# A change to a kernel

A Trainium2 kernel in raw Bass. Each change is traced through the code before it is run; then its result is given, and at the end why.

## The inputs

From the reference program:

~~~python
D_MODEL = 2048
BATCH = 1
SEQ = 512
DEPTH = 2
D_MIX = D_MODEL
MLA_HEADS = 6
QK_NOPE = 128
QK_ROPE = 64
QK_HEAD = QK_NOPE + QK_ROPE
V_HEAD = 128
Q_LORA = 512
KV_LORA = 256
MLA_WIDTH = MLA_HEADS * V_HEAD
ROPE_THETA = 10000.0
Q_BLOCK = 128
CONV_WIDTH = 512
CONV_K = 31
SSD_HEADS = 12
SSD_HEAD_DIM = 64
SSD_WIDTH = SSD_HEADS * SSD_HEAD_DIM
SSD_GROUPS = 2
SSD_STATE = 128
SSD_CONV_K = 4
SSD_CHUNK = 128
SSD_XBC = SSD_WIDTH + 2 * SSD_GROUPS * SSD_STATE
NORM_EPS = 1e-6
LN_EPS = 1e-5
IN_SPLITS = (Q_LORA, KV_LORA, QK_ROPE, MLA_WIDTH,
             2 * CONV_WIDTH, CONV_WIDTH,
             SSD_WIDTH, SSD_XBC, SSD_HEADS)
D_IN_PROJ = sum(IN_SPLITS)
kernel_name = 'hybrid_mla_conformer_ssd_parallel'
_drawn_inputs = setup_inputs
def setup_inputs(seed: int = 0) -> dict:
    key = jax.random.key(seed)
    ks = jax.random.split(key, 24)
    f32 = jnp.float32
    def nrm(k, shape, fan_in):
        return jax.random.normal(k, shape, f32) * (fan_in ** -0.5)
    def gain(k, shape):
        return 1.0 + 0.02 * jax.random.normal(k, shape, f32)
    def small(k, shape):
        return 0.02 * jax.random.normal(k, shape, f32)
    dt0 = jnp.exp(jax.random.uniform(ks[17], (DEPTH, SSD_HEADS), f32, math.log(1e-3), math.log(1e-1)))
    return {
        'x': jax.random.normal(ks[0], (BATCH, SEQ, D_MODEL), f32),
        'norm_g': gain(ks[1], (DEPTH, D_MODEL)),
        'w_in': nrm(ks[2], (DEPTH, D_MODEL, D_IN_PROJ), D_MODEL),
        'q_a_norm': gain(ks[3], (DEPTH, Q_LORA)),
        'w_q_b': nrm(ks[4], (DEPTH, Q_LORA, MLA_HEADS * QK_HEAD), Q_LORA),
        'kv_a_norm': gain(ks[5], (DEPTH, KV_LORA)),
        'w_kv_b': nrm(ks[6], (DEPTH, KV_LORA, MLA_HEADS * (QK_NOPE + V_HEAD)), KV_LORA),
        'q_norm': gain(ks[7], (DEPTH, QK_HEAD)),
        'k_norm': gain(ks[8], (DEPTH, QK_HEAD)),
        'conv_dw_w': nrm(ks[9], (DEPTH, CONV_K, CONV_WIDTH), CONV_K),
        'conv_dw_b': small(ks[10], (DEPTH, CONV_WIDTH)),
        'conv_ln_g': gain(ks[11], (DEPTH, CONV_WIDTH)),
        'conv_ln_b': small(ks[12], (DEPTH, CONV_WIDTH)),
        'conv_pw_w': nrm(ks[13], (DEPTH, CONV_WIDTH, CONV_WIDTH), CONV_WIDTH),
        'ssd_conv_w': nrm(ks[14], (DEPTH, SSD_CONV_K, SSD_XBC), SSD_CONV_K),
        'ssd_conv_b': small(ks[15], (DEPTH, SSD_XBC)),
        'ssd_dt_bias': dt0 + jnp.log(-jnp.expm1(-dt0)),
        'ssd_A_log': jnp.log(jax.random.uniform(ks[18], (DEPTH, SSD_HEADS), f32, 1.0, 16.0)),
        'ssd_D': gain(ks[19], (DEPTH, SSD_HEADS)),
        'ssd_norm_g': gain(ks[20], (DEPTH, SSD_WIDTH)),
        'w_out': nrm(ks[21], (DEPTH, D_MIX, D_MODEL), D_MIX),
    }
def setup_inputs(seed=0):
    import zlib
    import numpy as np
    out = dict(_drawn_inputs(seed))
    spreads = {}
    factors = {'q_a_norm': 8.0,
     'kv_a_norm': 8.0,
     'q_norm': 8.0,
     'k_norm': 8.0,
     'conv_dw_b': 6.513,
     'conv_ln_g': 8.0,
     'conv_ln_b': 8.0,
     'ssd_conv_b': 2.691,
     'ssd_D': 7.408,
     'ssd_norm_g': 3.996}
    for name, (base, spread) in spreads.items():
        noise = np.random.default_rng([zlib.crc32(name.encode()), seed]).standard_normal(out[name].shape)
        drawn = base * np.exp(spread * noise) if base else spread * noise
        out[name] = __import__('jax').numpy.asarray(drawn.astype(out[name].dtype))
    for name, factor in factors.items():
        out[name] = (out[name] * factor).astype(out[name].dtype)
    return out
~~~

## The kernel

This version passes the check below. Parts that the changes do not touch are left out, as marked.

~~~python
from contextlib import ExitStack
import math
import numpy as np
import concourse.bass as bass
from concourse import mybir
F32 = mybir.dt.float32
F32R = mybir.dt.float32r
ALU = mybir.AluOpType
ACT = mybir.ActivationFunctionType
AX_X = mybir.AxisListType.X
P = 128
D_MODEL, SEQ, DEPTH = 2048, 512, 2
HEADS, NOPE, ROPE, VDIM = 6, 128, 64, 128
QK_HEAD = NOPE + ROPE
Q_LORA, KV_LORA = 512, 256
CONV_WIDTH, CONV_K = 512, 31
SSD_HEADS, SSD_P, SSD_N, SSD_K = 12, 64, 128, 4
SSD_WIDTH = SSD_HEADS * SSD_P
NORM_EPS, LN_EPS = 1e-6, 1e-5
ROPE_THETA = 10000.0
KX = D_MODEL // P
NT = SEQ // P
GH = SSD_HEADS // 2
SCALE = 1.0 / math.sqrt(QK_HEAD)
_OFF = dict(zip(("cq", "ckv", "kpe", "gmla", "uconv", "gconv", "z", "xbc", "dt"),
# ... lines 26 to 40 left out
TILES = tiles_in()
XBC_CHANNELS = [3 * g + i if i < 3 else 6 + 2 * (i - 3) + g for g in range(2) for i in range(5)]
def hooks():
    h = {}
    def put(u, *task):
        h.setdefault(u, []).append(task)
    put(0, "rx")
    put(8, "cq_sum")
    put(12, "ckv_sum")
    put(13, "v", 0)
    put(14, "v", 1)
    put(15, "kd_turn")
    put(17, "acs")
    put(19, "acs_turn")
    for p in range(3):
        put(16 + 4 * p, "proj", p)
        put(18 + 4 * p, "head_sum", p)
    for u in range(28, 54):
        put(u, "attend", u - 28)
    for s in range(8):
        put(54 + 2 * s, "ssd_a", s)
        put(56 + 2 * s, "ssd_b", s)
    for u in range(56, 70, 2):
        h[u].sort(reverse=True)
    put(71, "ln_mean")
    put(74, "ln_var")
    for f in range(4):
        put(77 + f, "pw", f)
    return h
def steps():
    s, units, hk = [], [], hooks()
    def unit(*what):
        units.append(what)
        return len(units) - 1
    for j in range(len(TILES)):
        for half in range(2):
            s.append(("in", (j, half), [unit("in", j, half)]))
            for name, *args in hk.get(2 * j + half, []):
                own = []
                if name == "v":
                    own = [unit("v", args[0])]
                if name == "proj":
                    own = [unit("qn", args[0]), unit("qrkn", args[0])]
                if name == "pw":
                    own = [unit("pw", args[0])]
                s.append((name, tuple(args), own))
    s.append(("ssd_sum", (), []))
    for f in range(KX):
        for half in range(2):
            s.append(("out", (f, half), [unit("out", f, half)]))
    return s, units
STEPS, UNITS = steps()
def finished_in_attention(j):
    return TILES[j][0] == "xbc" and j <= 25
def tile_columns(j):
    return sum(n for _, n in TILES[j][2])
def unit_width(what):
    if what[0] == "in":
        return 8 * tile_columns(what[1])
    return {"v": 2 * 3 * VDIM, "qn": 1024, "qrkn": 1024, "pw": 4 * P, "out": 1024}[what[0]]
WIDTHS = [unit_width(w) for w in UNITS]
STARTS = np.cumsum([0] + [P * w for w in WIDTHS]).tolist()
NU = len(UNITS)
TILE_UNIT = [UNITS.index(("in", j, 1)) for j in range(len(TILES))] + [UNITS.index(("out", f, 1)) for f in range(KX)]
STAGE, RING = 2, 3
assert NU % STAGE == 0 and NU % RING == 0
PARAM_COLS = {}
# ... lines 108 to 113 left out
NPAR = _at
ACT_CHAIN, DVE_CHAIN = 32, 358
NCONST = 2 * SEQ + 3 * P
class Signal:
    def __init__(self, nc, ctx, name, per_layer, credit=0):
        self.name, self.per_layer, self.credit, self.made = name, per_layer, credit, 0
        self.sem = ctx.enter_context(nc.semaphore(name))
    def at(self, layer, n):
        return layer * self.per_layer + (self.credit + n)
    def next(self, layer):
        self.made += 1
        return self.at(layer, self.made)
def hybrid_kernel(nc, x, weights, params, consts, out, acs_rows):
    ctx = ExitStack()
    with ctx:
# ... lines 129 to 131 left out
        def region(size):
            at = used[0]
            used[0] += size + (-size) % 32
            assert used[0] <= nc.sbuf_usable_end, used[0]
            return at
        def sb(name, shape, dt=F32, at=None):
            size = 4 * int(np.prod(shape[1:]))
            return nc.alloc_sbuf_tensor_at(name, shape, dt, offset=region(size) if at is None else at)
        def ps(name):
            return ctx.enter_context(nc.psum_tensor(name, [P, SEQ], F32))
        hhi = sb("hhi", [P, KX, SEQ], F32R)
        hlo = sb("hlo", [P, KX, SEQ], F32R)
        at_xg = region(4 * KX * SEQ)
        xg = sb("xg", [P, KX, SEQ], F32, at_xg)
# ... lines 146 to 150 left out
        cos, sin = const[:, 0:SEQ], const[:, SEQ:2 * SEQ]
# ... lines 152 to 158 left out
        rcq = sb("rcq", [P, SEQ])
        rckv = sb("rckv", [P, SEQ])
        temp = sb("temp", [P, SEQ])
        temp2 = sb("temp2", [P, SEQ])
# ... lines 163 to 167 left out
        PADC = CONV_K - 1
# ... lines 169 to 182 left out
        QK = [[qk[p][:, i, :] for i in range(6)] for p in range(2)]
# ... lines 184 to 188 left out
        kr2 = sb("kr2", [P, SEQ])
        sqkp = sb("sqkp", [P, SEQ])
        e0 = region(8192)
        sqh = sb("sqh", [P, 4, SEQ], F32, e0)
# ... lines 193 to 201 left out
        sqz, csum = kr2, sqkp
# ... lines 203 to 208 left out
        S = [ps("S0"), ps("S1")]
        T = [ps("T0"), ps("T1")]
        M, O = ps("M"), ps("O")
        def par(name, i=0, n=1):
            at = PARAM_COLS[name][0] + i
            return pv[:, at:at + n]
        def sig(name, per_layer, credit=0):
            return Signal(nc, ctx, name, per_layer, credit)
        first_set, first_sq, first_added, pool_go = (ctx.enter_context(nc.semaphore(n))
# ... lines 218 to 228 left out
        unit_used = sig("unit_used", NU, credit=RING)
# ... lines 230 to 233 left out
        h_hi = sig("h_hi", 2 * KX)
        h_lo = sig("h_lo", 2 * KX)
# ... lines 236 to 263 left out
        head_sum = sig("head_sum", 12)
# ... lines 265 to 292 left out
        pw_taken = sig("pw_taken", 4)
        ssd_sq = sig("ssd_sq", 1)
        ssd_sum = sig("ssd_sum", 1)
        ssd_r = sig("ssd_r", 1)
        branch_ready = sig("branch_ready", 6)
# ... lines 298 to 320 left out
        def _(pool):
            pool.sem_inc(x_free.sem, 1)
            def go():
                pool.sem_inc(pool_go, 1)
            for i in range(8):
                pool.wait_ge(unit_used.sem, unit_used.at(0, 1 + i))
                go()
                pool.dma_start(out[:, 2 * i * SEQ:(2 * i + 2) * SEQ],
                               x[:, 2 * i * SEQ:(2 * i + 2) * SEQ]).then_inc(out_copied.sem, 16)
                pool.wait_ge(out_copied.sem, 16 * (i + 1))
            with pool.Fori(0, DEPTH) as layer:
                for name, args, own in STEPS:
# ... lines 333 to 337 left out
                    if name == "ssd_a":
# ... lines 339 to 346 left out
                        pool.dma_start(acsb[:, :, :].rearrange("p h l -> p (h l)"),
                                                      rows.to_broadcast([P, GH * P])).then_inc(acsb_loaded.sem, 16)
                    if name == "out" and args[1] == 0:
                        f = args[0]
                        if f == 0:
                            pool.wait_ge(ssd_taken.sem, ssd_taken.at(layer, 8))
                        if f >= 2:
                            pool.wait_ge(acc_taken.sem, acc_taken.at(layer, len(TILES) + f - 1))
                        go()
                        pool.dma_start(xr[f % 2][:, :], out[:, f * SEQ:(f + 1) * SEQ]).then_inc(res_loaded[f % 2].sem, 16)
                        if f >= 1:
                            pool.wait_ge(x_ready.sem, x_ready.at(layer, f))
                            go()
                            pool.dma_start(out[:, (f - 1) * SEQ:f * SEQ], xg[:, f - 1, :]).then_inc(x_stored.sem, 16)
                pool.wait_ge(x_ready.sem, x_ready.at(layer, KX))
                go()
                pool.dma_start(out[:, (KX - 1) * SEQ:KX * SEQ], xg[:, KX - 1, :]).then_inc(x_stored.sem, 16)
                pool.wait_ge(x_stored.sem, x_stored.at(layer, 16 * KX))
                pool.sem_inc(x_free.sem, 1)
        @block.tensor
        def _(pe):
            def three(out, a, b, c, d, start, stop):
                nc.tensor.matmul(out, a, c, start=start, stop=False)
                nc.tensor.matmul(out, a, d, start=False, stop=False)
                return nc.tensor.matmul(out, b, c, start=False, stop=stop)
            def full(out, a, b, start=True, stop=True):
                return nc.tensor.matmul(out, a, b, start=start, stop=stop)
            def w(u, at, n):
                return whi[u % RING][:, at:at + n], wlo[u % RING][:, at:at + n]
            pe.sem_inc(unit_used.sem, RING)
            pe.wait_ge(const_loaded.sem, 16)
            with pe.Fori(0, DEPTH) as layer:
                def total(signal, parts, bank):
                    last = None
                    for i, part in enumerate(parts):
                        last = full(bank[:, :], ones[:, :], part, i == 0, i == len(parts) - 1)
                    last.then_inc(signal.sem, 1)
                for name, args, own in STEPS:
                    for u in own:
                        pe.wait_ge(lo_done.sem, lo_done.at(layer, u + 1))
                    if name == "in":
# ... lines 388 to 391 left out
                        for k8 in range(8):
                            k = 8 * half + k8
                            if j == 0:
                                pe.wait_ge(h_lo.sem, h_lo.at(layer, k + 1))
                            last = three(acc[j % 2][0:m, :], *w(u, k8 * m, m), hhi[:, k, :], hlo[:, k, :],
                                         k == 0, k == KX - 1)
                        last.then_inc(unit_used.sem, 1)
                    elif name == "rx":
                        pe.wait_ge(sqx_ready.sem, sqx_ready.at(layer, 0))
# ... lines 401 to 425 left out
                    elif name == "v":
# ... lines 427 to 430 left out
                        for t in range(NT):
# ... lines 432 to 438 left out
                            if t < NT - 1:
                                last.then_inc(v_done.sem, 1)
                        last.then_inc(unit_used.sem, 1)
                    elif name == "proj":
                        p = args[0]
# ... lines 444 to 448 left out
                        for i in range(5):
# ... lines 450 to 460 left out
                            if i < 4:
                                last.then_inc(proj_done.sem, 1)
                        last.then_inc(unit_used.sem, 2)
                    elif name == "head_sum":
                        p = args[0]
                        pe.wait_ge(sq_ready.sem, sq_ready.at(layer, p + 1))
                        for i in range(4):
                            full((S + T)[i][:, :], ones[:, :], sqh[:, i, :]).then_inc(head_sum.sem, 1)
                    elif name == "attend":
                        n = args[0]
                        if n < 24:
# ... lines 472 to 479 left out
                            full(S[n % 2][:, 0:width], QK[p][h][:, q], QK[p][3 + h][:, 0:width], True, False)
                            full(S[n % 2][:, 0:width], QK[p][2][r, q], QK[p][5][r, 0:width], False, True).then_inc(scores_done.sem, 1)
                        if 1 <= n <= 24:
                            m = n - 1
# ... lines 484 to 538 left out
                    elif name == "pw":
                        f, u = args[0], own[0]
                        bank = [O, M][f % 2]
                        if f == 0:
                            pe.wait_ge(o_taken.sem, o_taken.at(layer, 24))
                            pe.wait_ge(conv_r.sem, conv_r.at(layer, 1))
                        if f >= 2:
                            pe.wait_ge(pw_taken.sem, pw_taken.at(layer, f - 1))
                        for k in range(4):
                            pe.wait_ge(pw_lo.sem, pw_lo.at(layer, k + 1))
                            last = three(bank[:, :], *w(u, k * P, P), pwhi[:, k, :], pwlo[:, k, :], k == 0, k == 3)
                        last.then_inc(unit_used.sem, 1)
                    elif name == "ssd_sum":
                        pe.wait_ge(ssd_sq.sem, ssd_sq.at(layer, 1))
                        pe.wait_ge(pw_taken.sem, pw_taken.at(layer, 4))
                        total(ssd_sum, [sqz[:, :]], M)
                    elif name == "out":
                        f, half = args
                        u, a = own[0], acc[(f + 1) % 2]
                        if half == 0:
                            pe.wait_ge(acc_taken.sem, acc_taken.at(layer, len(TILES) + f - 1))
                        for k8 in range(8):
                            i = 8 * half + k8
                            k = i
                            if f == 0:
                                pe.wait_ge(h_lo.sem, h_lo.at(layer, KX + i + 1))
                            last = three(a[:, :], *w(u, k8 * P, P), hhi[:, k, :], hlo[:, k, :], i == 0, i == KX - 1)
                        last.then_inc(unit_used.sem, 1)
        @block.scalar
        def _(act):
            act.wait_ge(const_loaded.sem, 16)
            for i in range(4):
                act.wait_ge(x_loaded[i].sem, 16)
                for k in range(4 * i, 4 * i + 4):
                    t = [temp, temp2][k % 2]
                    if k >= 2:
                        act.wait_ge(first_added, k - 1)
                    nc.scalar.activation(t[:, :], xg[:, k, :], ACT.Square).then_inc(first_sq, 1)
            with act.Fori(0, DEPTH) as layer:
                def a(signal, out, in_, func, **more):
                    signal = signal or act_chain
                    nc.scalar.activation(out, in_, func, **more).then_inc(signal.sem, 1)
                    act.wait_ge(signal.sem, signal.next(layer))
                def split(u):
                    if u >= NU:
                        return
                    act.wait_ge(stage_loaded[u % STAGE].sem, stage_loaded[u % STAGE].at(layer, 16 * (u // STAGE + 1)))
                    act.wait_ge(unit_used.sem, unit_used.at(layer, u - RING + 1))
                    w = WIDTHS[u]
                    nc.scalar.activation(whi[u % RING][:, 0:w], stage[u % STAGE][:, 0:w], ACT.Copy).then_inc(hi_done.sem, 1)
                def rsqrt(signal, out, total, n, eps, turn=None):
                    a(None, out, total, ACT.Ln, scale=1.0 / n, bias=eps_col[0:out.shape[0], eps:eps + 1])
                    a(signal, out, out, ACT.Exp, scale=-0.5)
# ... lines 592 to 596 left out
                for k in range(KX):
                    nc.scalar.activation(hhi[:, k, :], xg[:, k, :], ACT.Identity, scale=par("norm_g", k)).then_inc(h_hi.sem, 1)
                tanhs = [0]
                def tanh(scale=1.0, src=None):
                    tanhs[0] += 1
                    act.wait_ge(tanh_in.sem, tanh_in.at(layer, tanhs[0]))
                    a(tanh_done, temp2[:, :], temp[:, :] if src is None else src, ACT.Tanh, scale=scale)
                for name, args, own in STEPS:
                    for u in own:
                        split(u + RING)
                    if name == "in" and args[1] == 1:
                        kind, i, _ = TILES[args[0]]
                        if kind in ("cq", "ckv"):
                            act.wait_ge(acc_taken.sem, acc_taken.at(layer, args[0] + 1))
                            hi, g = (cqhi, "qa") if kind == "cq" else (ckvhi, "kva")
                            nc.scalar.activation(hi[:, i, :], temp[:, :], ACT.Identity, scale=par(g, i)).then_inc(cq_hi.sem, 1)
                        if kind == "kpe":
                            act.wait_ge(kr_half.sem, kr_half.at(layer, 1))
# ... lines 615 to 617 left out
                        if kind == "xbc":
                            ch = XBC_CHANNELS[i]
                            act.wait_ge(acc_taken.sem, acc_taken.at(layer, args[0] + 1))
                            nc.scalar.activation(xb[i // 5][:, i % 5, :], raw[:, 3:3 + SEQ], ACT.Identity,
                                                 scale=par("scw", SSD_K * ch + 3),
                                                 bias=par("scb", ch)).then_inc(tap3_done.sem, 1)
                            if not finished_in_attention(args[0]):
                                tanh(1.0, xb[i // 5][:, i % 5, :])
# ... lines 626 to 645 left out
                    elif name == "v":
                        hf = args[0]
                        for t in range(NT):
                            if t < NT - 1:
                                act.wait_ge(v_done.sem, v_done.at(layer, (NT - 1) * hf + t + 1))
                            else:
                                act.wait_ge(unit_used.sem, unit_used.at(layer, own[0] + 1))
                            nc.scalar.activation(value[:, t, 384 * hf:384 * hf + 384], (S + T)[t][:, 0:384],
                                                            ACT.Identity, scale=rkc[:, t:t + 1]).then_inc(v_taken.sem, 1)
# ... lines 655 to 660 left out
                    elif name == "head_sum":
                        p = args[0]
                        for i in range(4):
                            act.wait_ge(head_sum.sem, head_sum.at(layer, 4 * p + i + 1))
                            a(None, sqh[:, i, :], (S + T)[i][:, :], ACT.Ln, scale=1.0 / QK_HEAD, bias=eps_col[:, 0:1])
                        for i in range(4):
                            a(head_r, sqh[:, i, :], sqh[:, i, :], ACT.Exp, scale=-0.5)
                    elif name == "attend":
# ... lines 669 to 676 left out
                        if 1 <= n <= 24:
# ... lines 678 to 680 left out
                            if m >= 2:
                                act.wait_ge(o_done.sem, o_done.at(layer, m - 1))
                            nc.scalar.activation(probT[m % 2][:, 0:width], T[m % 2][:, 0:width], ACT.Copy).then_inc(probT_taken.sem, 1)
                        if n < 24:
                            width = (n % 4 + 1) * P
# ... lines 686 to 690 left out
                    elif name == "ssd_a":
# ... lines 692 to 698 left out
                        act.wait_ge(seg_in.sem, seg_in.at(layer, s + 1))
                        a(seg_exp, mt[:, :, :], mt[:, :, :], ACT.Exp)
                    elif name == "ln_var":
                        act.wait_ge(conv_sum.sem, conv_sum.at(layer, 2))
                        rsqrt(conv_r, rckv[:, :], M[:, :], CONV_WIDTH, 1)
                        for j in range(4):
                            tanh()
                            act.wait_ge(pw_in.sem, pw_in.at(layer, j + 1))
                            a(pw_hi, pwhi[:, j, :], cacc[:, j, :], ACT.Copy)
                    elif name == "ssd_sum":
                        act.wait_ge(unit_used.sem, unit_used.at(layer, TILE_UNIT[len(TILES) - 1] + 1))
                        act.wait_ge(ssd_sq.sem, ssd_sq.at(layer, 1))
                        for k in range(KX):
                            if k == 2:
                                act.wait_ge(ssd_sum.sem, ssd_sum.at(layer, 1))
                                rsqrt(ssd_r, rcq[:, :], M[:, :], SSD_WIDTH, 0)
                            if k >= 10:
                                act.wait_ge(branch_ready.sem, branch_ready.at(layer, k - 9))
                            nc.scalar.activation(hhi[:, k, :], xg[:, k, :], ACT.Copy).then_inc(h_hi.sem, 1)
        @block.vector
        def _(dve):
            nc.vector.memset(ones[:, :], 1.0).then_inc(first_set, 1)
            nc.vector.memset(eps_col[:, 0:1], NORM_EPS).then_inc(first_set, 1)
            nc.vector.memset(eps_col[:, 1:2], LN_EPS).then_inc(first_set, 1)
            dve.sem_inc(lo_done.sem, STAGE)
            dve.wait_ge(const_loaded.sem, 16)
            dve.wait_ge(first_set, 3)
            for k in range(KX):
                dve.wait_ge(first_sq, k + 1)
                t = [temp, temp2][k % 2]
                if k == 0:
                    nc.vector.tensor_copy(sqx, t[:, :]).then_inc(first_added, 1)
                else:
                    dve.wait_ge(first_added, k)
                    nc.vector.tensor_tensor(sqx, sqx, t[:, :], ALU.add).then_inc(first_added, 1)
            dve.wait_ge(first_added, KX)
            dve.sem_inc(x_ready.sem, KX)
            dve.sem_inc(sqx_ready.sem, 1)
            with dve.Fori(0, DEPTH) as layer:
                def d(signal, ins, go=False):
                    signal = signal or dve_chain
                    ins.then_inc(signal.sem, 1)
                    value = signal.next(layer)
                    if not go:
                        dve.wait_ge(signal.sem, value)
                def mark(signal):
                    dve.sem_inc(signal.sem, 1)
                    signal.made += 1
                def tt(signal, out, x, y, op, go=False):
                    d(signal, nc.vector.tensor_tensor(out, x, y, op), go)
                def ts(signal, out, x, s1, op0, s2=None, op1=None, go=False):
                    if op1 is None:
                        d(signal, nc.vector.tensor_scalar(out, x, s1, None, op0), go)
                    else:
                        d(signal, nc.vector.tensor_scalar(out, x, s1, s2, op0, op1), go)
                def stt(signal, out, x, s, y, op0, op1, go=False):
                    d(signal, nc.vector.scalar_tensor_tensor(out=out, in0=x, scalar=s, in1=y, op0=op0, op1=op1), go)
                def split(u):
                    if u >= NU:
                        return
                    dve.wait_ge(hi_done.sem, hi_done.at(layer, u + 1))
                    w = WIDTHS[u]
                    nc.vector.tensor_tensor(wlo[u % RING][:, 0:w], stage[u % STAGE][:, 0:w],
                                                       whi[u % RING][:, 0:w].bitcast(F32), ALU.subtract).then_inc(lo_done.sem, 1)
                tanhs = [0]
                def silu(signal, out, y):
                    if taps_open[0]:
                        convolve(1)
                    tanhs[0] += 1
                    dve.wait_ge(tanh_done.sem, tanh_done.at(layer, tanhs[0]))
                    stt(signal, out, temp2[:, :], 1.0, y, ALU.add, ALU.mult)
                def evac(j, out, half=False, rows=P):
                    dve.wait_ge(unit_used.sem, unit_used.at(layer, TILE_UNIT[j] + 1))
                    if j == 0:
                        dve.wait_ge(rx_ready.sem, rx_ready.at(layer, 1))
                        dve.wait_ge(x_free.sem, x_free.at(layer, 0))
                    if half:
                        stt(acc_taken, out, acc[j % 2][0:rows, :], 0.5, rx[0:rows, :], ALU.mult, ALU.mult)
                    else:
                        tt(acc_taken, out, acc[j % 2][0:rows, :], rx[0:rows, :], ALU.mult)
                def rope(x, rows):
                    tt(None, temp[0:rows, :], x[0:rows], cos[0:rows], ALU.mult)
                    for b in range(0, rows, 64):
                        for s, o in ((b, b + 32), (b + 32, b)):
                            tt(None, temp2[o:o + 32, :], x[s:s + 32], sin[s:s + 32], ALU.mult)
                taps_open = [False]
                taps = [(j + i, k) for j in (0, 2) for k in range(CONV_K) for i in range(2)]
                def convolve(n):
                    for _ in range(min(n, len(taps))):
                        j, k = taps.pop(0)
                        src = glu[:, j, k:k + SEQ]
                        wt = par("dww", CONV_K * j + k)
                        if k == 0:
                            ins = nc.vector.tensor_scalar(cacc[:, j, :], src, wt, par("dwb", j), ALU.mult, ALU.add)
                        else:
                            dve.wait_ge(tap_done.sem, tap_done.at(layer, CONV_K * 4 - len(taps) - 2))
                            ins = nc.vector.scalar_tensor_tensor(out=cacc[:, j, :], in0=src, scalar=wt,
                                                                 in1=cacc[:, j, :], op0=ALU.mult, op1=ALU.add)
                        ins.then_inc(tap_done.sem, 1)
                dve.wait_ge(params_ready.sem, params_ready.at(layer, 1))
                ts(None, par("scw", 0, 10 * SSD_K + 10), par("scw", 0, 10 * SSD_K + 10), 0.5, ALU.mult)
                for u in range(RING):
                    split(u)
                for k in range(KX):
                    dve.wait_ge(h_hi.sem, h_hi.at(layer, k + 1))
                    nc.vector.scalar_tensor_tensor(out=hlo[:, k, :], in0=xg[:, k, :], scalar=par("norm_g", k),
                                                           in1=hhi[:, k, :].bitcast(F32), op0=ALU.mult,
                                                           op1=ALU.subtract).then_inc(h_lo.sem, 1)
                def finish_xbc(i):
                    ch = XBC_CHANNELS[i]
                    o = xb[i // 5][:, i % 5, :]
                    dve.wait_ge(tap3_done.sem, tap3_done.at(layer, i + 1))
                    for k in range(3):
                        stt(tanh_in if k == 2 else None, o, raw[:, k:k + SEQ], par("scw", SSD_K * ch + k), o,
                            ALU.mult, ALU.add)
                    silu(xb_ready, o, o)
                for name, args, own in STEPS:
                    for u in own:
                        split(u + RING)
                    if name == "in" and args == (17, 0):
                        taps_open[0] = True
                    if name == "in" and args[1] == 0 and 34 <= 2 * args[0] < 54:
                        convolve(1)
                    if name == "in" and args[1] == 0 and 2 * args[0] >= 54:
                        convolve(2)
                    if name == "in" and args[1] == 1:
                        j = args[0]
                        kind, i, _ = TILES[j]
                        if kind in ("cq", "ckv"):
                            evac(j, temp[:, :])
                            sq = sqc if kind == "cq" else sqkv
                            if i == 0:
# ... lines 831 to 847 left out
                        elif kind in ("gmla", "gconv"):
                            if kind == "gconv" and i == 0:
                                dve.wait_ge(scores_done.sem, scores_done.at(layer, 24))
                            evac(j, temp[:, :], half=True)
                            mark(tanh_in)
                            silu(None, xg[:, i if kind == "gmla" else 6 + i, :], temp[:, :])
                        elif kind == "z":
                            evac(j, temp[:, :], half=True)
                            mark(tanh_in)
                            silu(None, temp[:, :], temp[:, :])
                            tt(None, xg[:, 10 + i, :], xg[:, 10 + i, :], temp[:, :], ALU.mult)
                            if i == 0:
                                tt(None, sqz[:, :], xg[:, 10, :], xg[:, 10, :], ALU.mult)
                            else:
                                tt(None, temp[:, :], xg[:, 10 + i, :], xg[:, 10 + i, :], ALU.mult)
                                tt(ssd_sq if i == 5 else None, sqz[:, :], sqz[:, :], temp[:, :], ALU.add)
                        elif kind == "ua":
                            if i == 0:
                                dve.wait_ge(unit_used.sem, unit_used.at(layer, UNITS.index(("qrkn", 2)) + 1))
                            d(None, nc.vector.memset(glu[:, i, 0:PADC], 0.0))
                            evac(j, glu[:, i, PADC:PADC + SEQ], half=True)
                        elif kind == "ug":
# ... lines 870 to 900 left out
                    elif name == "proj":
                        p = args[0]
                        for i in range(5):
                            if i == 4 or (p == 2 and i == 3):
                                dve.wait_ge(unit_used.sem, unit_used.at(layer, own[1] + 1))
                            else:
                                dve.wait_ge(proj_done.sem, proj_done.at(layer, 4 * p + i + 1))
                            proj_scale = rcq if i < 3 else rckv
                            tt(proj_taken, QK[p][i], (S + T + [M])[i][:, :], proj_scale[:, :], ALU.mult)
                        dve.wait_ge(sq_part.sem, sq_part.at(layer, p + 1))
                        tt(None, sqh[0:64, 0, :], sqh[0:64, 0, :], temp2[0:64, :], ALU.add)
                        tt(None, sqh[64:128, 1, :], sqh[64:128, 1, :], temp2[64:128, :], ALU.add)
                        tt(None, sqh[0:64, 2, :], sqh[0:64, 2, :], sqkp[0:64, :], ALU.add)
                        tt(sq_ready, sqh[0:64, 3, :], sqh[0:64, 3, :], sqkp[0:64, :], ALU.add)
                    elif name == "head_sum":
                        p = args[0]
                        q = QK[p]
                        dve.wait_ge(head_r.sem, head_r.at(layer, 4 * p + 4))
                        dve.wait_ge(kr_both.sem, kr_both.at(layer, 1))
                        for h in range(2):
                            r = slice(64 * h, 64 * h + 64)
                            stt(None, q[h], q[h], par("qn"), sqh[:, h, :], ALU.mult, ALU.mult)
                            stt(None, q[2][r], q[2][r], par("qr")[r], sqh[r, h, :], ALU.mult, ALU.mult)
                            stt(None, q[3 + h], q[3 + h], par("kn"), sqh[:, 2 + h, :], ALU.mult, ALU.mult)
                            tt(None, q[5][r], kr2[r, :], sqh[r, 2 + h, :], ALU.mult)
                        rope(q[2], P)
                        tt(qk_ready, q[2], temp[:, :], temp2[:, :], ALU.add)
                    elif name == "attend":
                        n = args[0]
                        if n < 24:
                            qb, width = n % 4, (n % 4 + 1) * P
                            dve.wait_ge(scores_done.sem, scores_done.at(layer, n + 1))
                            diag = S[n % 2][:, qb * P:(qb + 1) * P]
                            tt(None, diag, diag, mask, ALU.add)
                            d(None, nc.vector.tensor_reduce(rmax, S[n % 2][:, 0:width], AX_X, ALU.max))
                            ts(max_ready, negm, rmax, -SCALE, ALU.mult)
                        if 2 <= n:
                            m = n - 2
                            h, q = m // 4, slice((m % 4) * P, (m % 4 + 1) * P)
                            dve.wait_ge(o_done.sem, o_done.at(layer, m + 1))
                            tt(o_taken, xg[:, h, q], O[:, q], xg[:, h, q], ALU.mult)
                        if n < 24:
                            if n >= 8:
                                convolve(2)
                            dve.wait_ge(exp_done.sem, exp_done.at(layer, n + 1))
                            d(rinv_ready, nc.vector.reciprocal(rinv, rsum))
                        if n % 2 == 1 and finished_in_attention((n + 27) // 2):
                            finish_xbc(TILES[(n + 27) // 2][1])
                        elif n >= 8:
                            convolve(2)
                    elif name == "ssd_a":
                        s = args[0]
                        g, c = s // NT, s % NT
                        own_t = slice(12 * c + 6 * g, 12 * c + 6 * g + 6)
                        b = slice(c * P, c * P + P)
                        dve.wait_ge(acsb_loaded.sem, acsb_loaded.at(layer, 16 * (s + 1)))
                        dve.wait_ge(acs_ready.sem, acs_ready.at(layer, 1))
                        if s:
# ... lines 959 to 1009 left out
                    elif name == "ln_var":
                        dve.wait_ge(conv_r.sem, conv_r.at(layer, 1))
                        ts(None, par("lng", 0, 8), par("lng", 0, 8), 0.5, ALU.mult)
                        for i in range(4):
                            tt(None, temp[:, :], cacc[:, i, :], rckv[:, :], ALU.mult)
                            ts(None, temp[:, :], temp[:, :], par("lng", i), ALU.mult, par("lnb", i), ALU.add)
                            mark(tanh_in)
                            silu(pw_in, cacc[:, i, :], temp[:, :])
                            dve.wait_ge(pw_hi.sem, pw_hi.at(layer, i + 1))
                            tt(pw_lo, pwlo[:, i, :], cacc[:, i, :], pwhi[:, i, :].bitcast(F32), ALU.subtract)
                    elif name == "pw":
                        f = args[0]
                        dve.wait_ge(unit_used.sem, unit_used.at(layer, own[0] + 1))
                        tt(pw_taken, xg[:, 6 + f, :], [O, M][f % 2][:, :], xg[:, 6 + f, :], ALU.mult)
                    elif name == "ssd_sum":
                        for k in range(10):
                            dve.wait_ge(h_hi.sem, h_hi.at(layer, KX + k + 1))
                            nc.vector.tensor_tensor(hlo[:, k, :], xg[:, k, :], hhi[:, k, :].bitcast(F32),
                                                    ALU.subtract).then_inc(h_lo.sem, 1)
                            if k >= 4:
                                if k == 4:
                                    dve.wait_ge(ssd_r.sem, ssd_r.at(layer, 1))
                                stt(branch_ready, xg[:, 6 + k, :], xg[:, 6 + k, :], par("sng", k - 4), rcq[:, :],
                                    ALU.mult, ALU.mult)
                        for k in range(10, KX):
                            dve.wait_ge(h_hi.sem, h_hi.at(layer, KX + k + 1))
                            nc.vector.tensor_tensor(hlo[:, k, :], xg[:, k, :], hhi[:, k, :].bitcast(F32),
                                                    ALU.subtract).then_inc(h_lo.sem, 1)
                    elif name == "out" and args[1] == 1:
                        f = args[0]
                        n = len(TILES) + f + 1
                        dve.wait_ge(unit_used.sem, unit_used.at(layer, TILE_UNIT[n - 1] + 1))
                        dve.wait_ge(res_loaded[f % 2].sem, res_loaded[f % 2].at(layer, 16 * (f // 2 + 1)))
                        if f == 0:
                            dve.wait_ge(h_lo.sem, h_lo.at(layer, 2 * KX))
                        tt(acc_taken, xg[:, f, :], acc[(f + 1) % 2][:, :], xr[f % 2][:, :], ALU.add)
                        mark(x_ready)
                        if f == 0:
# ... lines 1048 to 1052 left out
def host_weights(w_in, w_q_b, w_kv_b, conv_pw_w, w_out):
# ... lines 1054 to 1057 left out
    w_out = w_out.reshape(DEPTH, KX, P, D_MODEL)
    def rows(blocks):
        return blocks.transpose(0, 2, 1, 3).reshape(DEPTH, P, -1)
    out = []
# ... lines 1062 to 1084 left out
    def feature(v):
        return v.reshape(DEPTH, -1, P).transpose(0, 2, 1)
    def taps(v):
        return v.reshape(DEPTH, v.shape[1], -1, P).transpose(0, 3, 2, 1).reshape(DEPTH, P, -1)
    def twice(v):
        return np.concatenate([v, v], axis=1)[:, :, None]
    def every(v):
        return np.broadcast_to(v[:, None, :], (DEPTH, P, v.shape[1]))
    qn, kn = a["q_norm"], a["k_norm"]
# ... lines 1094 to 1103 left out
def host_consts():
    half = ROPE // 2
    freq = np.float32(ROPE_THETA) ** (-np.arange(half, dtype=np.float32) / np.float32(half))
    angle = np.arange(SEQ, dtype=np.float32)[:, None] * freq[None, :].astype(np.float32)
    c, s = np.cos(angle).T.astype(np.float32), np.sin(angle).T.astype(np.float32)
    i = np.arange(P)
    return np.concatenate([
        np.concatenate([c, c, c, c]), np.concatenate([s, -s, s, -s]), np.eye(P),
        (i[:, None] <= i[None, :]), np.where(i[None, :] <= i[:, None], 0.0, -1e30)], axis=1).astype(np.float32)
def kernel(x, **a):
# ... lines 1114 to 1124 left out
    args = [nc.dram_tensor(n, v.shape, F32, kind="ExternalInput").ap() for n, v in arrays.items()]
    args.append(nc.dram_tensor("y_features", (P, KX * SEQ), F32, kind="ExternalOutput").ap())
    args.append(nc.dram_tensor("acs_rows", (NT * SSD_HEADS, P), F32).ap())
# ... lines 1128 to 1131 left out
~~~

## The check

Each version is built for the chip and then run in the instruction-level simulator with its race detector on. The run must end, and the outputs must be finite and agree with the reference within bounds. A version can fail by a data race, a semaphore race, a deadlock, NaN or inf, wrong values, a read of memory that it has not written, or a refusal by the build. The simulator fills memory that was never written with NaN and refuses most reads of bytes that still belong to an earlier tile.

## Change 1, to the kernel above

~~~diff
--- before.py
+++ after.py
@@ -53,8 +53,12 @@
     put(17, "acs")
     put(19, "acs_turn")
     for p in range(3):
+        put(18 + 4 * p, "head_sum", p)
+        put(19 + 4 * p, "head_apply", p, 0)
+        put(20 + 4 * p, "head_apply", p, 1)
+        put(21 + 4 * p, "rotate", p)
+    for p in range(3):
         put(16 + 4 * p, "proj", p)
-        put(18 + 4 * p, "head_sum", p)
     for u in range(28, 54):
         put(u, "attend", u - 28)
     for s in range(8):
@@ -63,7 +67,7 @@
     for u in range(56, 70, 2):
         h[u].sort(reverse=True)
     put(71, "ln_mean")
-    put(74, "ln_var")
+    put(73, "ln_var")
     for f in range(4):
         put(77 + f, "pw", f)
     return h
@@ -548,10 +552,6 @@
                             pe.wait_ge(pw_lo.sem, pw_lo.at(layer, k + 1))
                             last = three(bank[:, :], *w(u, k * P, P), pwhi[:, k, :], pwlo[:, k, :], k == 0, k == 3)
                         last.then_inc(unit_used.sem, 1)
-                    elif name == "ssd_sum":
-                        pe.wait_ge(ssd_sq.sem, ssd_sq.at(layer, 1))
-                        pe.wait_ge(pw_taken.sem, pw_taken.at(layer, 4))
-                        total(ssd_sum, [sqz[:, :]], M)
                     elif name == "out":
                         f, half = args
                         u, a = own[0], acc[(f + 1) % 2]
@@ -561,6 +561,10 @@
                             i = 8 * half + k8
                             k = i
                             if f == 0:
+                                if k == 5:
+                                    pe.wait_ge(ssd_sq.sem, ssd_sq.at(layer, 1))
+                                    pe.wait_ge(pw_taken.sem, pw_taken.at(layer, 4))
+                                    total(ssd_sum, [sqz[:, :]], M)
                                 pe.wait_ge(h_lo.sem, h_lo.at(layer, KX + i + 1))
                             last = three(a[:, :], *w(u, k8 * P, P), hhi[:, k, :], hlo[:, k, :], i == 0, i == KX - 1)
                         last.then_inc(unit_used.sem, 1)
@@ -707,9 +711,9 @@
                             a(pw_hi, pwhi[:, j, :], cacc[:, j, :], ACT.Copy)
                     elif name == "ssd_sum":
                         act.wait_ge(unit_used.sem, unit_used.at(layer, TILE_UNIT[len(TILES) - 1] + 1))
-                        act.wait_ge(ssd_sq.sem, ssd_sq.at(layer, 1))
+                        act.wait_ge(pw_taken.sem, pw_taken.at(layer, 4))
                         for k in range(KX):
-                            if k == 2:
+                            if k == 8:
                                 act.wait_ge(ssd_sum.sem, ssd_sum.at(layer, 1))
                                 rsqrt(ssd_r, rcq[:, :], M[:, :], SSD_WIDTH, 0)
                             if k >= 10:
@@ -777,10 +781,11 @@
                     else:
                         tt(acc_taken, out, acc[j % 2][0:rows, :], rx[0:rows, :], ALU.mult)
                 def rope(x, rows):
-                    tt(None, temp[0:rows, :], x[0:rows], cos[0:rows], ALU.mult)
+                    tt(None, temp[0:rows, :], x[0:rows], cos[0:rows], ALU.mult, go=True)
                     for b in range(0, rows, 64):
                         for s, o in ((b, b + 32), (b + 32, b)):
-                            tt(None, temp2[o:o + 32, :], x[s:s + 32], sin[s:s + 32], ALU.mult)
+                            tt(None, temp2[o:o + 32, :], x[s:s + 32], sin[s:s + 32], ALU.mult,
+                               go=(b, o) != (rows - 64, b))
                 taps_open = [False]
                 taps = [(j + i, k) for j in (0, 2) for k in range(CONV_K) for i in range(2)]
                 def convolve(n):
@@ -804,6 +809,11 @@
                     nc.vector.scalar_tensor_tensor(out=hlo[:, k, :], in0=xg[:, k, :], scalar=par("norm_g", k),
                                                            in1=hhi[:, k, :].bitcast(F32), op0=ALU.mult,
                                                            op1=ALU.subtract).then_inc(h_lo.sem, 1)
+                def split_branch(first, end):
+                    for k in range(first, end):
+                        dve.wait_ge(h_hi.sem, h_hi.at(layer, KX + k + 1))
+                        nc.vector.tensor_tensor(hlo[:, k, :], xg[:, k, :], hhi[:, k, :].bitcast(F32),
+                                                ALU.subtract).then_inc(h_lo.sem, 1)
                 def finish_xbc(i):
                     ch = XBC_CHANNELS[i]
                     o = xb[i // 5][:, i % 5, :]
@@ -818,7 +828,7 @@
                     if name == "in" and args == (17, 0):
                         taps_open[0] = True
                     if name == "in" and args[1] == 0 and 34 <= 2 * args[0] < 54:
-                        convolve(1)
+                        convolve(2)
                     if name == "in" and args[1] == 0 and 2 * args[0] >= 54:
                         convolve(2)
                     if name == "in" and args[1] == 1:
@@ -856,6 +866,8 @@
                             mark(tanh_in)
                             silu(None, temp[:, :], temp[:, :])
                             tt(None, xg[:, 10 + i, :], xg[:, 10 + i, :], temp[:, :], ALU.mult)
+                            if i == 5:
+                                split_branch(0, 3)
                             if i == 0:
                                 tt(None, sqz[:, :], xg[:, 10, :], xg[:, 10, :], ALU.mult)
                             else:
@@ -912,17 +924,18 @@
                         tt(None, sqh[64:128, 1, :], sqh[64:128, 1, :], temp2[64:128, :], ALU.add)
                         tt(None, sqh[0:64, 2, :], sqh[0:64, 2, :], sqkp[0:64, :], ALU.add)
                         tt(sq_ready, sqh[0:64, 3, :], sqh[0:64, 3, :], sqkp[0:64, :], ALU.add)
-                    elif name == "head_sum":
-                        p = args[0]
+                    elif name == "head_apply":
+                        p, h = args
                         q = QK[p]
                         dve.wait_ge(head_r.sem, head_r.at(layer, 4 * p + 4))
                         dve.wait_ge(kr_both.sem, kr_both.at(layer, 1))
-                        for h in range(2):
-                            r = slice(64 * h, 64 * h + 64)
-                            stt(None, q[h], q[h], par("qn"), sqh[:, h, :], ALU.mult, ALU.mult)
-                            stt(None, q[2][r], q[2][r], par("qr")[r], sqh[r, h, :], ALU.mult, ALU.mult)
-                            stt(None, q[3 + h], q[3 + h], par("kn"), sqh[:, 2 + h, :], ALU.mult, ALU.mult)
-                            tt(None, q[5][r], kr2[r, :], sqh[r, 2 + h, :], ALU.mult)
+                        r = slice(64 * h, 64 * h + 64)
+                        stt(None, q[h], q[h], par("qn"), sqh[:, h, :], ALU.mult, ALU.mult, go=True)
+                        stt(None, q[2][r], q[2][r], par("qr")[r], sqh[r, h, :], ALU.mult, ALU.mult, go=True)
+                        stt(None, q[3 + h], q[3 + h], par("kn"), sqh[:, 2 + h, :], ALU.mult, ALU.mult, go=True)
+                        tt(None, q[5][r], kr2[r, :], sqh[r, 2 + h, :], ALU.mult)
+                    elif name == "rotate":
+                        q = QK[args[0]]
                         rope(q[2], P)
                         tt(qk_ready, q[2], temp[:, :], temp2[:, :], ALU.add)
                     elif name == "attend":
@@ -940,13 +953,13 @@
                             dve.wait_ge(o_done.sem, o_done.at(layer, m + 1))
                             tt(o_taken, xg[:, h, q], O[:, q], xg[:, h, q], ALU.mult)
                         if n < 24:
-                            if n >= 8:
+                            if n >= 6:
                                 convolve(2)
                             dve.wait_ge(exp_done.sem, exp_done.at(layer, n + 1))
                             d(rinv_ready, nc.vector.reciprocal(rinv, rsum))
                         if n % 2 == 1 and finished_in_attention((n + 27) // 2):
                             finish_xbc(TILES[(n + 27) // 2][1])
-                        elif n >= 8:
+                        elif n >= 6:
                             convolve(2)
                     elif name == "ssd_a":
                         s = args[0]
@@ -1022,19 +1035,14 @@
                         dve.wait_ge(unit_used.sem, unit_used.at(layer, own[0] + 1))
                         tt(pw_taken, xg[:, 6 + f, :], [O, M][f % 2][:, :], xg[:, 6 + f, :], ALU.mult)
                     elif name == "ssd_sum":
-                        for k in range(10):
-                            dve.wait_ge(h_hi.sem, h_hi.at(layer, KX + k + 1))
-                            nc.vector.tensor_tensor(hlo[:, k, :], xg[:, k, :], hhi[:, k, :].bitcast(F32),
-                                                    ALU.subtract).then_inc(h_lo.sem, 1)
-                            if k >= 4:
-                                if k == 4:
-                                    dve.wait_ge(ssd_r.sem, ssd_r.at(layer, 1))
-                                stt(branch_ready, xg[:, 6 + k, :], xg[:, 6 + k, :], par("sng", k - 4), rcq[:, :],
-                                    ALU.mult, ALU.mult)
+                        split_branch(3, 10)
+                        dve.wait_ge(ssd_r.sem, ssd_r.at(layer, 1))
                         for k in range(10, KX):
-                            dve.wait_ge(h_hi.sem, h_hi.at(layer, KX + k + 1))
-                            nc.vector.tensor_tensor(hlo[:, k, :], xg[:, k, :], hhi[:, k, :].bitcast(F32),
-                                                    ALU.subtract).then_inc(h_lo.sem, 1)
+                            stt(branch_ready, xg[:, k, :], xg[:, k, :], par("sng", k - 10), rcq[:, :], ALU.mult,
+                                ALU.mult, go=k < KX - 1)
+                            if k >= 12:
+                                split_branch(k - 2, k - 1)
+                        split_branch(KX - 2, KX)
                     elif name == "out" and args[1] == 1:
                         f = args[0]
                         n = len(TILES) + f + 1
~~~

### Trace

1. Hunks in order.
- `hooks()`: `head_sum` at 18/22/26, new `head_apply` at 19/23/27 (h=0) and 20/24/28 (h=1), new `rotate` at 21/25/29, all placed before the `proj` loop; `ln_var` moves from 74 to 73.
- PE: the `ssd_sum` branch goes; its two waits and `total(..., M)` run inside `out` f=0 at k=5.
- ACT `ssd_sum`: the wait on `ssd_sq` becomes `pw_taken` 4; `rsqrt` moves from k=2 to k=8.
- DVE `rope`: only the last op waits; `temp`, `temp2`.
- `split_branch(first, end)`: writes `hlo`, raises `h_lo`.
- `convolve` counts rise (units 34 to 53, and n >= 6).
- z, i=5: `split_branch(0, 3)`.
- `head_sum` on DVE becomes `head_apply` and `rotate`, with `go=True`.
- DVE `ssd_sum`: new order of `branch_ready` and `h_lo`.

2. Are the hook lists in a safe order? Since the new loop comes first: h[20] = head_apply(0,1), proj 1; h[24] = head_apply(1,1), proj 2; h[28] = head_apply(2,1), attend 0; h[29] = rotate 2, attend 1. `h[u].sort(reverse=True)` covers 56 to 68 only. New names carry `own = []`, so units and weights are unchanged. Engines without a matching printed branch skip them.

3. Does proj 1 overwrite `sqh` while head_apply(0,1) reads it? ACT's proj lines are left out, but the squares depend on QK[1], which DVE writes by `tt(proj_taken, QK[p][i], ...)` after head_apply(0,1). The last op there, `tt(None, q[5][r], ...)`, has no go, so DVE waits for a `dve_chain` value that counts the three earlier ops too. The reads are complete before `proj_taken` 6. The same holds at 24. At 28, softmax buffers that may share `e0` follow `max_ready`, which DVE raises in attend 0, after head_apply(2,1).

4. Is dropping the waits within `head_apply` safe? For h=0 the outputs are q[0], q[2] rows 0-63, q[3], q[5] rows 0-63; the inputs are each op's own old value, `sqh` slices, `kr2`. No op reads another's output. The two SBUF inputs of each op start at the same partition (0 or 64), so the Vector page's different-quadrant hang cannot arise.

5. `rope`: with rows=128 the (s,o) order is (0,32), (32,0), (64,96), (96,64). `go=(b, o) != (rows - 64, b)` is false only at b=64, o=64, the last. With rows=64 it is false only at b=0, o=0, again last. The Trainium skill's Vector page says the DRAIN does not make same-engine read-after-write safe, so a wait is needed before `temp + temp2`; the last op's chain count supplies it for all five writes.

6. `temp`/`temp2` at 21, 25, 29: the preceding tile step ends its tanh exchange when `silu` waits `tanh_done` and `d` waits the result. proj 1 at 20 reads `temp2`, and its later `tt(sq_ready, ...)` waits. Rotate 0 then overwrites `temp2` freely, and touches QK[0] while proj 1 fills QK[1]. The next ACT tanh needs a `tanh_in` raised after `qk_ready` was waited. That closes the sharing.

7. Can the later `qk_ready` deadlock? It is raised for p=0 after DVE proj 1, and for p=2 after DVE attend 0. PE proj 1 must not wait for `qk_ready` 1, nor attend 0 for `qk_ready` 3. Those PE waits (444-448, 472-479) are left out. What the banks need is the end of ACT's Ln, after which ACT raises `head_r`; QK[0] itself needs only `qk_ready` 1. Not decidable from print, so a residual risk.

8. Chain totals: `dve_chain` gets 8 increments per pair from the head work plus 5 from `rope`, as before; `branch_ready` still gets 6, `h_lo` 16 more, `act_chain` the same. `DVE_CHAIN` 358 and `ACT_CHAIN` 32 need no change.

9. `convolve`: does it reach `glu` channels 2 and 3, at tap 62, too early? Taps still start at (17,0). New rate: per tile 2 + 4 + 4 = 10 without `finish_xbc` (11 where the tile itself calls `silu`), 2 + 4 + 1 + 2 = 9 with it. Tiles 17 to 22 give at most about 60, so tap 62 comes around tile 23, against about 25 before. `tiles_in` is partly left out. NU % 3 == 0 implies 41 tiles; an order with ua/ug pairs in tiles 13 to 20 and five xbc in 21 to 25 fits the hooks, and has `glu` 3 by tile 20. The wait `CONV_K * 4 - len(taps) - 2` follows the tap index, so it moves along; `min(n, len(taps))` bounds the rest.

10. `ln_var` at 73: it stays between tiles 36 and 37 on all engines, so `tanhs` counts pair the same on ACT and DVE. `ln_mean` at 71 is still before it. No cycle appears.

11. z i=5: `split_branch(0, 3)` waits `h_hi` KX+1..KX+3. ACT raises these after in(40,1) is used (the wait `evac(40)` already passed), after its tile 40 tanh, and after `pw_taken` 4. DVE raises `pw_taken` 4 in pw 3 at unit 80, before tile 40's second half at 81. So DVE can proceed. `hlo` may be rewritten since PE finished all input tiles.

12. ACT's early copies without `ssd_sq`: k=0..5 read attention results, each completed by a waited `o_taken`; k=6..9 read `xg[:, 6 + f]`, covered by `pw_taken` 4. k >= 10 waits `branch_ready`. Does the moved sum form a cycle? PE runs k=0..4 on `h_lo` KX+1..KX+5; DVE supplies 3 from z and the rest from `split_branch(3, 10)`, needing `h_hi` through k=7, which ACT gives before its k=8 wait. PE at k=5 waits `ssd_sq` (DVE, end of z5) and writes M, then ACT continues with `rsqrt`, k=8, 9. It resolves.

13. Does the sum inside an open group harm it? The group is in acc[1], the sum in M, separate `ps` tensors. The PSUM page has `first_mm` clear only its own bank's bits, so acc[1] keeps accumulating. M is free: `pw_taken` 4 closes pw 3's read. In this step `rcq` is written only after `ssd_sum`.

14. DVE branch loop: k=10, 11 stt; k=12..15 stt then split k-2 = 10..13; then 14, 15. `h_lo` order stays 0..15. split 10 reads xg[10] written with go: it waits `h_hi` KX+11, which ACT raises after `branch_ready` 1, a completion count. Progress: ACT k=10 waits value 1, met before DVE waits for it. The last stt waits for 6, all on DVE itself.

15. Weighing: no printed access is unordered and no printed cycle remains. The riskiest new access is `split_branch(k - 2, k - 1)` after an unwaited stt, closed by ACT's `branch_ready.at(layer, k - 9)` before `h_hi`. What remains open is a hidden `qk_ready` wait on PE (deadlock) or an earlier tap than its `glu` data. The forecast is a pass.

Verdict before the run: it passes the check (chance of passing: 77 in 100).

### Result

The version passed the check.

## Why change 1 passed

A near version deadlocked:

~~~text
DeadlockException: Deadlock detected!
simulate(): machine quiescent with 13 timeline(s) still parked — deadlock:
  Core 0: DVE waits for ACT, ACT waits for PE, PE waits for DVE.
  The program has branches, so an instruction said to be still to come may never run.
  Core 0: DVE is stuck at I-10560 (TensorTensor, kernel.py:818): h_hi (Sem124) is 16 and must be >= 17. ACT I-5778 (Activation, kernel.py:603) adds 1 on each pass of its loop, and ACT is stuck in that loop at I-7332; 31 more instructions would add to it.
[cut]
~~~

From that version to this one (the hunks that bear on the fault; 2 others are left out):

~~~diff
--- before.py
+++ after.py
@@ -89,9 +89,8 @@
                     own = [unit("pw", args[0])]
                 s.append((name, tuple(args), own))
+    s.append(("ssd_sum", (), []))
     for f in range(KX):
         for half in range(2):
             s.append(("out", (f, half), [unit("out", f, half)]))
-            if (f, half) == (0, 0):
-                s.append(("ssd_sum", (), []))
     return s, units
 STEPS, UNITS = steps()
@@ -711,13 +710,11 @@
                             act.wait_ge(pw_in.sem, pw_in.at(layer, j + 1))
                             a(pw_hi, pwhi[:, j, :], cacc[:, j, :], ACT.Copy)
-                    elif name == "out" and args == (0, 0):
+                    elif name == "ssd_sum":
                         act.wait_ge(unit_used.sem, unit_used.at(layer, TILE_UNIT[len(TILES) - 1] + 1))
                         act.wait_ge(pw_taken.sem, pw_taken.at(layer, 4))
-                        for k in range(8):
-                            nc.scalar.activation(hhi[:, k, :], xg[:, k, :], ACT.Copy).then_inc(h_hi.sem, 1)
-                    elif name == "ssd_sum":
-                        act.wait_ge(ssd_sum.sem, ssd_sum.at(layer, 1))
-                        rsqrt(ssd_r, rcq[:, :], M[:, :], SSD_WIDTH, 0)
-                        for k in range(8, KX):
+                        for k in range(KX):
+                            if k == 8:
+                                act.wait_ge(ssd_sum.sem, ssd_sum.at(layer, 1))
+                                rsqrt(ssd_r, rcq[:, :], M[:, :], SSD_WIDTH, 0)
                             if k >= 10:
                                 act.wait_ge(branch_ready.sem, branch_ready.at(layer, k - 9))
@@ -1038,8 +1035,6 @@
                         dve.wait_ge(unit_used.sem, unit_used.at(layer, own[0] + 1))
                         tt(pw_taken, xg[:, 6 + f, :], [O, M][f % 2][:, :], xg[:, 6 + f, :], ALU.mult)
-                    elif name == "out" and args == (0, 0):
-                        split_branch(3, 8)
                     elif name == "ssd_sum":
-                        split_branch(8, 10)
+                        split_branch(3, 10)
                         dve.wait_ge(ssd_r.sem, ssd_r.at(layer, 1))
                         for k in range(10, KX):
~~~

It holds because `s.append(("ssd_sum", (), []))` stands before the `out` steps and owns no unit. ACT and DVE therefore make the second `hhi`/`hlo` pass before the weight `split(u + RING)` of `out` (0, 0).

That split waits `unit_used.at(layer, u - RING + 1)` with its own argument. For the unit u of `out` (0, 0) this means that u itself has been used, so PE must first finish its first eight k. Those need `h_lo` KX+1 to KX+8.

The near version put the `hhi` copies 0 to 7 in ACT's branch for `out` (0, 0), after that split. The message reports `h_hi` at 16 where 17 is needed. The DVE TensorTensor is likely the first subtract of `split_branch(0, 3)`, in z with i=5. DVE then waits for an ACT copy, ACT for PE's `out` (0, 0), and PE for DVE's `h_lo`. The stuck I-7332 is likely that split.

The near version's `split_branch(3, 8)` also stood after DVE's own split of the same step, which would close a like cycle (not run).

In this version PE takes the sum at k == 5, needing `h_lo` only through k=4 first. ACT issues copies 0 to 7 before it waits for `ssd_sum`, so both advance. The rule comes from the code, and the message confirms it.

On a chip. No chip run of this version is shown, and a pass in the simulator leaves that open.

The trace in hindsight. The passing forecast rested mainly on step 12, which showed that the moved sum, the copies and `h_lo` make progress. It did not consider the weight split of `out` (0, 0), the place where the near version broke. Its "needing `h_hi` through k=7" is inexact: PE's k=0 to 4 need `h_hi` only through k=4, and `split_branch(3, 10)` as a whole needs it through k=9; the conclusion stands.

Step 9, "NU % 3 == 0 implies 41 tiles", is false: NU is 2T + 44, so divisibility also admits 38 or 44. Step 10, "stays between tiles 36 and 37", is false of the old place: unit 74 follows `in` (37, 0), unit 73 follows `in` (36, 1). Tile 36's evacuation still precedes both and tile 37's follows both.

Steps 3, 7, 9 and 11 leaned on left-out lines or a guessed tile order. The result settles, for the simulator, that no hidden `qk_ready` wait deadlocks and that no tap reads `glu` too early.

To carry over. When work is moved between steps that begin with a ring-slot refill, check whether the refill waits for the step's own unit; whatever that unit consumes from the engine that waits there must be issued before the refill.
